# A change to a kernel

A Trainium2 kernel in Tile for eight cores. Each change is traced through the code before it is run; then its result is given, and at the end why.

## The inputs

From the reference program:

~~~python
D_MODEL = 2048
BATCH = 1
SEQ = 256
DEPTH = 2
HEAD_DIM = 128
N_HEADS = D_MODEL // HEAD_DIM
N_SB_HEADS = N_HEADS // 2
N_FOX_HEADS = N_HEADS - N_SB_HEADS
Q_BLOCK = 128
POOL_WINDOWS = (2, 4, 8, 16)
N_POOL_GROUPS = len(POOL_WINDOWS)
POOL_GROUP = D_MODEL // N_POOL_GROUPS
D_FF = ((int(8 * D_MODEL / 3) + 255) // 256) * 256
CONV_WIDTH = 3
N_MOD = 6
EPS = 1e-6
N_ATTN_LAYERS = (DEPTH + 1) // 2
N_POOL_LAYERS = DEPTH // 2
kernel_name = "stickbreak_fox_pool_convffn_adaln"
_drawn_inputs = setup_float32
def setup_float32(seed: int = 0) -> dict:
    key = jax.random.key(0)
    ks = jax.random.split(key, 16)
    n = jax.random.normal
    D, F2 = D_MODEL, 2 * D_FF
    return {
        "x": n(ks[0], (BATCH, SEQ, D), jnp.float32),
        "c": n(ks[1], (BATCH, D), jnp.float32),
        "w_mod": n(ks[2], (DEPTH, D, N_MOD * D), jnp.float32) * (0.5 * D ** -0.5),
        "b_mod": n(ks[3], (DEPTH, N_MOD * D), jnp.float32) * 0.02,
        "norm_gain": 1.0 + 0.1 * n(ks[4], (DEPTH, 2, D), jnp.float32),
        "w_attn_in": n(ks[5], (N_ATTN_LAYERS, D, 3 * D + N_FOX_HEADS), jnp.float32) * D ** -0.5,
        "b_forget": jax.random.uniform(ks[6], (N_ATTN_LAYERS, N_FOX_HEADS), jnp.float32, 1.0, 4.0),
        "w_attn_out": n(ks[7], (N_ATTN_LAYERS, D, D), jnp.float32) * D ** -0.5,
        "w_pool": n(ks[8], (N_POOL_LAYERS, N_POOL_GROUPS, POOL_GROUP, POOL_GROUP), jnp.float32) * POOL_GROUP ** -0.5,
        "pool_scale": 1.0 + 0.1 * n(ks[9], (N_POOL_LAYERS, D), jnp.float32),
        "w_up": n(ks[10], (DEPTH, D, F2), jnp.float32) * D ** -0.5,
        "conv_w": n(ks[11], (DEPTH, CONV_WIDTH, F2), jnp.float32) * CONV_WIDTH ** -0.5,
        "conv_b": n(ks[12], (DEPTH, F2), jnp.float32) * 0.02,
        "w_down": n(ks[13], (DEPTH, D_FF, D), jnp.float32) * D_FF ** -0.5,
        "final_gain": 1.0 + 0.1 * n(ks[14], (D,), jnp.float32),
    }
def setup_float32(seed=0):
    import zlib
    import numpy as np
    out = dict(_drawn_inputs(seed))
    spreads = {}
    factors = {'conv_b': 7.199}
    for name, (base, spread) in spreads.items():
        noise = np.random.default_rng([zlib.crc32(name.encode()), seed]).standard_normal(out[name].shape)
        drawn = base * np.exp(spread * noise) if base else spread * noise
        out[name] = __import__('jax').numpy.asarray(drawn.astype(out[name].dtype))
    for name, factor in factors.items():
        out[name] = (out[name] * factor).astype(out[name].dtype)
    return out
def setup_inputs():
    return {k: jnp.asarray(v).astype(jnp.bfloat16) for k, v in setup_float32(0).items()}
~~~

## The kernel

This version passes the check below.

~~~python
import ml_dtypes
import numpy as np
from concourse import bass, mybir
F32 = mybir.dt.float32
BF = mybir.dt.bfloat16
ACT = mybir.ActivationFunctionType
OP = mybir.AluOpType
AX = mybir.AxisListType
GROUPS = [list(range(8))]
D = 2048
KT = 16
FF = 5632
HID = 704
C0 = 384
C1 = HID - C0
EPS = 1e-6
NEG = -1e30
DEPTH_IN_FLIGHT = 3
WM = 6
UP_ORDER = (0, 1, 2, 5, 3, 4)
def input_shard_spec():
    eight = ("core_a", "core_b", "hbm")
    return {
        "x": (None, None, eight),
        "w_attn_out": (None, None, eight),
        "w_pool": (None, ("core_a", "core_b"), None, "hbm"),
        "w_down": (None, eight, None),
    }
def _tables():
    i = np.arange(128)
    bf = ml_dtypes.bfloat16
    common = np.zeros((128, 3, 128), np.float32)
    common[:, 0] = np.eye(128)
    common[:, 1] = np.where(i[:, None] >= i[None, :], NEG, 0.0)
    common[:, 2] = np.where(i[None, :] > i[:, None], NEG, 0.0)
    upper = np.where(i[:, None] >= i[None, :], -1.0, 0.0).astype(np.float32)
    band = np.zeros((8, 128, 3, 128), np.float32)
    per = np.zeros((8, 128, 8 + 256 + 128), np.float32)
    sel = np.zeros((8, 8, 256), np.float32)
    t = np.arange(256)
    for r in range(8):
        w = (2, 4, 8, 16)[r // 2]
        lag = i[None, :] - i[:, None]
        inside = ((lag >= 0) & (lag < w)).astype(np.float32)
        band[r, :, 0] = inside - np.diag(np.minimum(i + 1, w))
        band[r, :, 1] = inside - w * np.eye(128)
        band[r, :, 2] = ((lag + 128 >= 0) & (lag + 128 < w)).astype(np.float32)
        stick = 1.0 if r < 4 else 0.0
        per[r, :, 0] = 1.0 - stick
        per[r, :, 1] = 0.0 if r < 4 else NEG
        per[r, :, 2 + r // 2] = 1.0
        per[r, :, 8:264] = 1.0 / np.minimum(t + 1, w)
        per[r, :, 264:] = upper
        for h in range(2):
            sel[r, 2 * (r % 4) + h, h * 128 : h * 128 + 128] = 1.0
    return common.astype(bf), per, band.astype(bf), sel
def kernel(tc, ins, outs):
    nc = tc.nc
    out = outs[0]
    with (
        tc.sbuf_pool(name="cst", bufs=1) as cst,
        tc.sbuf_pool(name="wts", bufs=1) as wts,
        tc.sbuf_pool(name="tmp", bufs=2) as tmp,
        tc.psum_pool(name="psm", bufs=2) as psm,
        tc.manual_schedule(engines={mybir.EngineType.PE, mybir.EngineType.Activation, mybir.EngineType.DVE, mybir.EngineType.Pool}),
    ):
        common_np, fl_np, band_np, sel_np = _tables()
        t_common = nc.inline_tensor(common_np, "t_common")
        t_fl = nc.inline_tensor(fl_np, "t_fl")
        t_band = nc.inline_tensor(band_np, "t_band")
        t_sel = nc.inline_tensor(sel_np, "t_sel")
        nc.scalar.preload_act_table_set("natural_log_exp_and_others")
        pid = nc.sync.partition_id()
        pid_a = nc.scalar.partition_id()
        pid_g = nc.gpsimd.partition_id()
        pid_t = nc.tensor.partition_id()
        spare = ["ms"]
        def ps(tag, dt=F32, whole=False):
            tag = "ms" if whole and tag == "dn" else {"dn": "ms", "ms": spare[0]}.get(tag, tag)
            bufs = 4
            return psm.tile([128, 512 if dt == F32 else 1024], dt, tag=tag, bufs=bufs, name=f"ps_{tag}")
        bulk = []
        def load(dst, src, behind=None):
            ins_ = nc.sync.dma_start(out=dst, in_=src)
            if behind is not None:
                tc.add_manual_dep(
                    ins_.ins,
                    behind.ins.name,
                    mybir.DependencyInfo(mybir.DependencyClass.Sync, mybir.DependencyReason.SCHED_ONLY),
                    reason="let the exchange go first",
                )
            bulk.append(ins_)
            if len(bulk) > DEPTH_IN_FLIGHT:
                tc.add_manual_dep(
                    ins_.ins,
                    bulk[-1 - DEPTH_IN_FLIGHT].ins.name,
                    mybir.DependencyInfo(mybir.DependencyClass.Sync, mybir.DependencyReason.SCHED_ONLY),
                    reason="pace",
                )
            return ins_
        w_mod = [ins["w_mod"][l].rearrange("(k p) c -> p k c", p=128) for l in range(2)]
        def load_mod(l, j, behind=None):
            parts = []
            for q in range(2):
                w = wts.tile([128, 8, 256], BF, tag="wm", bufs=WM, name="wm")[:]
                load(w, w_mod[l][:, q * 8 : q * 8 + 8, bass.ds(pid * 256 + j * D, 256)], behind)
                parts.append(w)
            return parts
        x_tok = cst.tile([128, 2, 256], BF, name="x_tok")
        nc.scalar.dma_start(out=x_tok[:], in_=ins["x"][0].rearrange("(b p) c -> p b c", p=128))
        common = cst.tile([128, 3, 128], BF, name="common")
        nc.scalar.dma_start(out=common[:], in_=t_common[:])
        c_rows = cst.tile([16, 128], BF, name="c_rows")
        nc.scalar.dma_start(out=c_rows[:], in_=ins["c"][0, :].rearrange("(k p) -> k p", p=128))
        vec_rows = cst.tile([16, 256], BF, name="vec_rows")
        late_rows = cst.tile([2, 256], BF, name="late_rows")
        own_a = pid_a * 256
        nc.scalar.dma_start(
            out=vec_rows[0:12, :], in_=ins["b_mod"].rearrange("l (j c) -> (l j) c", c=D)[:, bass.ds(own_a, 256)]
        )
        nc.scalar.dma_start(
            out=vec_rows[12:16, :], in_=ins["norm_gain"].rearrange("l n c -> (l n) c")[:, bass.ds(own_a, 256)]
        )
        ident = common[:, 0, :]
        mask_s = common[:, 1, :]
        mask_f = common[:, 2, :]
        wm01 = load_mod(0, 1)
        wm00 = load_mod(0, 0)
        mean_w = cst.tile([128, 1], BF, name="mean_w")
        nc.vector.memset(mean_w[:], 1.0 / D)
        ones8 = cst.tile([8, 128], F32, name="ones8")
        nc.vector.memset(ones8[:], 1.0)
        neg_ones = cst.tile([128, 128], F32, name="neg_ones")
        nc.vector.memset(neg_ones[:], -1.0)
        eps_t = cst.tile([128, 1], F32, name="eps_t")
        nc.vector.memset(eps_t[:], EPS)
        one_t = cst.tile([128, 1], F32, name="one_t")
        nc.vector.memset(one_t[:], 1.0)
        class Block:
            def __init__(self, bufs, cut=1):
                n = len(bufs) * cut
                self.cm = tc.collective(replica_groups=GROUPS, shared_outs=[b[:] for b in bufs], sems=n)
                self.cc = self.cm.__enter__()
                size = 8 * 264 // cut
                self.bufs = bufs if cut == 1 else [b[:, i * size : i * size + size] for b in bufs for i in range(cut)]
                self.n = 0
            def send(self, dst, src, **pattern):
                recv = self.cc.sems[self.n]
                self.n += 1
                inc = self.cc.remote_dma_broadcast_einops(dst, src, remote_sem=recv, **pattern)
                self.cc.wait_inc(recv, inc, acquire=[dst])
                return dst
            def gather(self, src, width):
                flat = self.bufs[self.n][:, 0 : 8 * width]
                words = flat.bitcast(F32).rearrange("p (r f) -> p r f", r=8)
                self.send(words, src.bitcast(F32), repeat="R p f -> S p R f")
                return flat.rearrange("p (r f) -> p r f", r=8)
            def alltoall(self, src, width=256):
                g = self.bufs[self.n][:, 0 : 8 * width].rearrange("p (r f) -> p r f", r=8)
                return self.send(g, src, rearrange="R p S f -> S p R f")
            def close(self):
                assert self.n == len(self.bufs)
                self.cm.__exit__(None, None, None)
        def gx(n):
            return [tmp.tile([128, 8 * 264], BF, tag="gx", bufs=8, name=f"gx{i}") for i in range(n)]
        ss_all = cst.tile([128, 8, 2], F32, name="ss_all")
        blk = Block([ss_all, *gx(2)])
        ss = cst.tile([128, 2], F32, name="ss")
        for b in range(2):
            sq0 = tmp.tile([128, 256], F32, tag="ws", name="sq0", bufs=1)
            nc.scalar.activation(sq0[:], x_tok[:, b, :], ACT.Square, scale=float(D) ** -0.5, accum_out=ss[:, b : b + 1])
        blk.send(ss_all[:], ss[:], repeat="R p t -> S p R t")
        with tc.issue_after(blk.cc.last_trigger.ins):
            nc.gpsimd.dma_start(out=late_rows[0:1, :], in_=ins["pool_scale"][:, bass.ds(pid_g * 256, 256)])
            nc.gpsimd.dma_start(out=late_rows[1:2, :], in_=ins["pool_scale"][:, bass.ds(pid_g * 256, 256)])
            final_row = cst.tile([128, 256], BF, name="final_row")
            nc.gpsimd.dma_start(
                out=final_row[:],
                in_=ins["final_gain"][bass.ds(pid_g * 256, 256)].rearrange("(o c) -> o c", o=1).to_broadcast([128, 256]),
            )
            fl = cst.tile([128, 392], F32, name="fl")
            nc.gpsimd.dma_start(out=fl[:], in_=t_fl[bass.ds(pid_g, 1)].rearrange("a p f -> (a p) f"))
            sel = cst.tile([8, 256], F32, name="sel")
            nc.gpsimd.dma_start(out=sel[:], in_=t_sel[bass.ds(pid_g, 1)].rearrange("a p f -> (a p) f"))
            bfor = cst.tile([8, 1], BF, name="bfor")
            nc.gpsimd.dma_start(out=bfor[:], in_=ins["b_forget"][0, :].rearrange("(h o) -> h o", o=1))
            wf = cst.tile([128, KT, 8], BF, name="wf")
            nc.gpsimd.dma_start(
                out=wf[:], in_=ins["w_attn_in"][0][:, 3 * D : 3 * D + 8].rearrange("(k p) c -> p k c", p=128)
            )
            cv_rows = wts.tile([8, 2, HID], BF, tag="wmix", name="cv_rows")
            for src, row, n in ((ins["conv_w"].rearrange("l t c -> (l t) c"), 0, 6), (ins["conv_b"], 6, 2)):
                nc.gpsimd.dma_start(
                    out=cv_rows[row : row + n], in_=src.rearrange("a (s c) -> a s c", s=2)[:, :, bass.ds(pid_g * HID, HID)]
                )
            band = cst.tile([128, 3, 128], BF, name="band")
            nc.gpsimd.dma_start(out=band[:], in_=t_band[bass.ds(pid_g, 1)].rearrange("a p b f -> (a p) b f"))
            wd0 = wts.tile([128, 6 * D], BF, tag="wd0", bufs=1, name="wdn")
            nc.gpsimd.memset(wd0[64:128, 5 * D :], 0.0)
        not_stick = fl[:, 0:1]
        stick_bias = fl[:, 1:2]
        inv_count = fl[:, 8:264]
        upper = fl[:, 264:392]
        x = cst.tile([128, 2, 256], F32, name="x")
        px = ps("ms", BF)
        for b in range(2):
            for k in range(2):
                nc.tensor.transpose(
                    px[:, k * 256 + b * 128 : k * 256 + b * 128 + 128], x_tok[:, b, k * 128 : k * 128 + 128], ident
                )
        nc.vector.tensor_copy(x[:], px[:, 0:512].rearrange("p (k t) -> p k t", k=2))
        pv = ps("ms", BF)
        nc.tensor.transpose(pv[:, 36:52], c_rows[:], ident[0:16, 0:16])
        cvec = cst.tile([128, 16], F32, name="cvec")
        nc.vector.tensor_copy(cvec[:], pv[:, 36:52])
        cond = cst.tile([128, 16], BF, name="cond")
        ce = tmp.tile([128, 16], F32, name="ce", bufs=1)
        nc.scalar.activation(ce[:], cvec[:], ACT.Exp, scale=-1.0)
        nc.vector.tensor_scalar(ce[:], ce[:], 1.0, None, OP.add)
        nc.vector.reciprocal(ce[:], ce[:])
        nc.vector.tensor_tensor(cond[:], cvec[:], ce[:], OP.mult)
        def columns(rows, n, name):
            pv2 = ps("ms", BF)
            for k in range(2):
                nc.tensor.transpose(pv2[:, k * n : k * n + n], rows[:, k * 128 : k * 128 + 128], ident[0:n, 0:n])
            v = cst.tile([128, 2, n], F32, name=name)
            nc.vector.tensor_copy(v[:], pv2[:, 0 : 2 * n].rearrange("p (k v) -> p k v", k=2))
            return v
        def do_mod(l, j, parts):
            pm = ps("ms")
            for mt in range(2):
                for k in range(KT):
                    nc.tensor.matmul(
                        pm[:, mt : mt + 1],
                        parts[k // 8][:, k % 8, mt * 128 : mt * 128 + 128],
                        cond[:, k : k + 1],
                        start=(k == 0),
                        stop=(k == KT - 1),
                    )
            if not vec_box:
                vec_box.append(columns(vec_rows, 16, "vec"))
            vec = vec_box[0]
            res = cst.tile([128, 2], F32, name=f"mod{l}{j}")
            nc.vector.tensor_tensor(res[:], pm[:, 0:2], vec[:, :, l * 6 + j], OP.add)
            return res
        def mod(l, j):
            return do_mod(l, j, load_mod(l, j))
        def gain_of(l, n, sc):
            vec = vec_box[0]
            res = cst.tile([128, 2], F32, name=f"gain{l}{n}")
            nc.vector.scalar_tensor_tensor(res[:], sc[:], 1.0, vec[:, :, 12 + l * 2 + n], OP.add, OP.mult)
            return res
        def minus(v, name):
            res = cst.tile([128, 2], F32, name=name)
            nc.vector.tensor_scalar(res[:], v[:], -1.0, None, OP.mult)
            return res
        def half_of(t, hf):
            return t[:, :, hf * 128 : hf * 128 + 128]
        big = wts.tile([128, 6 * D], BF, tag="shared", bufs=1, name="wqkv")
        wqkv = big[:].rearrange("p (j k c) -> p j k c", j=3, k=KT)
        w_in = ins["w_attn_in"][0].rearrange("(k p) c -> p k c", p=128)
        def load_qkv(j, behind=None):
            for q in range(2):
                load(
                    wqkv[:, j, q * 8 : q * 8 + 8, :],
                    w_in[:, q * 8 : q * 8 + 8, bass.ds(pid * 256 + j * D, 256)],
                    behind,
                )
        load_qkv(0)
        vec_box = []
        gain = gain_of(0, 0, do_mod(0, 1, wm01))
        ssum = cst.tile([128, 2], F32, name="ssum0")
        nc.vector.tensor_reduce(ssum[:], ss_all[:].rearrange("p r t -> p t r"), axis=AX.X, op=OP.add)
        diag0 = tmp.tile([128, 2, 128], F32, tag="ws", name="diag0", bufs=1)
        for b in range(2):
            nc.vector.tensor_scalar(diag0[:, b, :], ident, ssum[:, b : b + 1], None, OP.mult)
        p2 = ps("ms")
        nc.tensor.matmul(p2[:, 0:256], neg_ones[:], diag0[:].rearrange("p b t -> p (b t)"), start=True, stop=True)
        rstd = cst.tile([128, 256], F32, name="rstd")
        nc.scalar.activation(rstd[:], p2[:, 0:256], ACT.Ln, bias=eps_t[:], scale=-1.0)
        nc.scalar.activation(rstd[:], rstd[:], ACT.Exp, scale=-0.5)
        sh = do_mod(0, 0, wm00)
        hh = {}
        for hf in range(2):
            tok = slice(hf * 128, hf * 128 + 128)
            xn = tmp.tile([128, 2, 128], F32, tag="part", name="xn")
            nc.vector.tensor_tensor(
                xn[:], half_of(x, hf), rstd[:, tok].unsqueeze(1).to_broadcast([128, 2, 128]), OP.mult
            )
            h = tmp.tile([128, 2, 128], BF, tag="sq", name="h")
            for k in range(2):
                last = nc.vector.tensor_scalar(
                    h[:, k, :], xn[:, k, :], gain[:, k : k + 1], sh[:, k : k + 1], OP.mult, OP.add
                )
            g = blk.gather(h[:].rearrange("p k t -> p (k t)"), 256)
            hh[hf] = g.rearrange("p r (k t) -> p (r k) t", k=2)
        blk.close()
        load_qkv(1, last)
        load_qkv(2)
        wm02 = load_mod(0, 2)
        wm04 = load_mod(0, 4)
        k_sb = cst.tile([128, 2, 256], BF, name="k_sb")
        v_sb = cst.tile([128, 2, 256], BF, name="v_sb")
        neg_f = cst.tile([8, 256], F32, name="neg_f")
        bfor32 = cst.tile([8, 1], F32, name="bfor32")
        nc.vector.tensor_copy(bfor32[:], bfor[:])
        ident32 = cst.tile([128, 128], F32, name="ident32")
        nc.vector.tensor_copy(ident32[:], ident)
        cv_mix = cst.tile([8, 128], BF, name="cv_mix")
        for s in range(2):
            nc.vector.tensor_copy(cv_mix[:, s * 64 : s * 64 + 64], cv_rows[:, s, 640:704])
        def softplus(dst, z, shape):
            a = tmp.tile(shape, F32, tag="spa", name=f"spa{shape[0]}", bufs=1)
            nc.scalar.activation(a[:], z, ACT.Abs)
            nc.scalar.activation(a[:], a[:], ACT.Exp, scale=-1.0)
            nc.scalar.activation(a[:], a[:], ACT.Ln, bias=one_t[0 : shape[0], :])
            nc.vector.scalar_tensor_tensor(dst, z, 0.0, a[:], OP.max, OP.add)
        blk = Block(gx(4))
        oo = {}
        def values(hf):
            h = hh[hf]
            pvv = ps("up")
            for k in range(KT):
                nc.tensor.matmul(
                    pvv[:, 0:256], h[:, k, :], wqkv[:, 2, k, :], start=(k == 0), stop=(k == KT - 1)
                )
            nc.vector.tensor_copy(v_sb[:, hf, :], pvv[:, 0:256])
        def attention(hf):
            h = hh[hf]
            nk = hf + 1
            n = 2 * nk * 128
            nkk = nk * 128
            q_sb = tmp.tile([128, 2, 128], BF, name="q_sb")
            def project(j):
                pq = ps("up")
                for hd in range(2):
                    for k in range(KT):
                        nc.tensor.matmul(
                            pq[:, hd * 128 : hd * 128 + 128],
                            wqkv[:, j, k, hd * 128 : hd * 128 + 128],
                            h[:, k, :],
                            start=(k == 0),
                            stop=(k == KT - 1),
                        )
                return pq[:, 0:256].rearrange("p (h t) -> p h t", h=2)
            nc.scalar.activation(q_sb[:], project(0), ACT.Copy, scale=128.0**-0.5)
            yield
            pf = ps("ms")
            for k in range(KT):
                nc.tensor.matmul(pf[0:8, 0:128], wf[:, k, :], h[:, k, :], start=(k == 0), stop=(k == KT - 1))
            zn = tmp.tile([8, 128], F32, tag="y0", name="zn")
            nc.vector.tensor_scalar(zn[:], pf[0:8, 0:128], bfor32[:], -1.0, OP.add, OP.mult)
            spf = tmp.tile([8, 128], F32, tag="y1", name="spf")
            softplus(spf[:], zn[:], [8, 128])
            nc.vector.tensor_tensor_scan(
                neg_f[:, hf * 128 : hf * 128 + 128],
                ones8[:],
                spf[:],
                0.0 if hf == 0 else neg_f[:, 127:128],
                OP.mult,
                OP.add,
            )
            yield
            nc.vector.tensor_copy(half_of(k_sb, hf), project(1))
            yield
            def scores(p, sp4):
                for hd in range(2):
                    for kb in range(nk):
                        dst = p[:, (hd * nk + kb) * 128 : (hd * nk + kb) * 128 + 128]
                        nc.tensor.matmul(
                            dst,
                            k_sb[:, hd, kb * 128 : kb * 128 + 128],
                            q_sb[:, hd, :],
                            start=True,
                            stop=(sp4 is None and kb < hf),
                        )
                        if kb == hf:
                            nc.tensor.matmul(dst, ident, mask_s, start=False, stop=(sp4 is None))
                        if sp4 is not None:
                            if kb + 1 < nk:
                                nc.tensor.matmul(dst, neg_ones[:], sp4[:, hd, kb + 1, :], start=False, stop=False)
                            nc.tensor.matmul(dst, upper[:], sp4[:, hd, kb, :], start=False, stop=True)
            zs = ps("ms")
            scores(zs, None)
            lg = ps("ms")
            for hd in range(2):
                dst = lg[:, hd * nkk : hd * nkk + nkk]
                nc.tensor.matmul(dst, q_sb[:, hd, :], k_sb[:, hd, 0:nkk], start=True, stop=False)
                nc.tensor.matmul(dst, sel[:, hd * 128 : hd * 128 + 128], neg_f[:, 0:nkk], start=False, stop=False)
                nc.tensor.matmul(dst[:, hf * 128 : hf * 128 + 128], ident, mask_f, start=False, stop=True)
            sp = tmp.tile([128, n], F32, tag="part", name=f"sp{hf}")
            softplus(sp[:], zs[:, 0:n], [128, n])
            mx = tmp.tile([128, 2], F32, name="mx")
            nc.vector.tensor_reduce(mx[:], lg[:, 0:n].rearrange("p (h k) -> p h k", h=2), axis=AX.X, op=OP.max)
            nc.vector.tensor_scalar(mx[:], mx[:], -1.0, None, OP.mult)
            pe = tmp.tile([128, n], F32, tag="part", name=f"pe{hf}")
            sm = tmp.tile([128, 2], F32, name="sm")
            for hd in range(2):
                nc.scalar.activation(
                    pe[:, hd * nkk : hd * nkk + nkk],
                    lg[:, hd * nkk : hd * nkk + nkk],
                    ACT.Exp,
                    bias=mx[:, hd : hd + 1],
                    accum_out=sm[:, hd : hd + 1],
                )
            nc.vector.reciprocal(sm[:], sm[:])
            nc.vector.tensor_scalar(sm[:], sm[:], not_stick, None, OP.mult)
            pn = tmp.tile([128, n], BF, tag="pn", name=f"pn{hf}", bufs=1)
            for hd in range(2):
                nc.vector.tensor_scalar(
                    pn[:, hd * nkk : hd * nkk + nkk], pe[:, hd * nkk : hd * nkk + nkk], sm[:, hd : hd + 1], None, OP.mult
                )
            yield
            zr = ps("ms")
            scores(zr, sp[:].rearrange("p (h b t) -> p h b t", h=2, b=nk))
            ws = tmp.tile([128, n], BF, tag="ws", name=f"ws{hf}", bufs=1)
            nc.scalar.activation(ws[:], zr[:, 0:n], ACT.Exp, bias=stick_bias)
            yield
            pt = ps("ms", BF)
            for i in range(2 * nk):
                nc.tensor.transpose(pt[:, i * 128 : i * 128 + 128], pn[:, i * 128 : i * 128 + 128], ident)
            wfx = tmp.tile([128, n], BF, tag="wfx", name=f"wfx{hf}", bufs=1)
            nc.vector.tensor_copy(wfx[:], pt[:, 0:n])
            yield
            po = ps("up")
            for hd in range(2):
                dst = po[:, hd * 128 : hd * 128 + 128]
                mm = [(w, kb) for w in (ws, wfx) for kb in range(nk)]
                for i, (w, kb) in enumerate(mm):
                    nc.tensor.matmul(
                        dst,
                        v_sb[:, kb, hd * 128 : hd * 128 + 128],
                        w[:, (hd * nk + kb) * 128 : (hd * nk + kb) * 128 + 128],
                        start=(i == 0),
                        stop=(i == len(mm) - 1),
                    )
            o = tmp.tile([128, 256], BF, tag="sq", name="o")
            nc.vector.tensor_copy(o[:], po[:, 0:256])
            oo[hf] = blk.gather(o[:], 256).rearrange("p r (k t) -> p (r k) t", k=2)
        def step(gen, n=1):
            for _ in range(n):
                next(gen, None)
        wm03 = load_mod(0, 3)
        wo = wts.tile([128, KT, 256], BF, tag="wo", name="wo")
        w_out = ins["w_attn_out"][0].rearrange("(k p) c -> p k c", p=128)
        for q in range(2):
            load(wo[:, q * 8 : q * 8 + 8, :], w_out[:, q * 8 : q * 8 + 8, :])
        def tap(l, t, mt):
            c = mt * 8 + (l * 3 + t if t < 3 else 6 + l)
            return cvv[:, c : c + 1]
        def residual(hf, p, g):
            for k in range(2):
                xv = x[:, k, hf * 128 : hf * 128 + 128]
                nc.vector.scalar_tensor_tensor(xv, p[:, k * 128 : k * 128 + 128], g[:, k : k + 1], xv, OP.mult, OP.add)
        def squares(hf, aside=False):
            sq = tmp.tile([128, 2, 128], BF, name="sq")
            if aside:
                nc.gpsimd.tensor_tensor(sq[:], half_of(x, hf), half_of(x, hf), OP.mult)
            else:
                nc.scalar.activation(sq[:], half_of(x, hf), ACT.Square)
            return sq
        def mean_square(sq):
            p1 = ps("ms")
            for k in range(2):
                nc.tensor.matmul(p1[:, 0:1], sq[:, k, :], mean_w[:], start=(k == 0), stop=(k == 1))
            return p1[:, 0:1]
        halo = {}
        sent = []
        def send_norm(hf, gain, width, front=None, aside=False):
            w = 2 * width + 2
            sq = squares(hf, aside)
            pay = tmp.tile([128, 264], BF, name="payload", bufs=3)
            for k in range(2):
                nc.vector.tensor_scalar(
                    pay[:, k * width + width - 128 : k * width + width],
                    x[:, k, hf * 128 : hf * 128 + 128],
                    gain[:, k : k + 1],
                    None,
                    OP.mult,
                )
            if front is not None:
                v = pay[:, 0:260].rearrange("p (k t) -> p k t", k=2)
                nc.vector.tensor_copy(v[:, :, 0:2], front)
                halo[hf] = v[:, :, 128:130]
            yield
            sent.append(nc.vector.tensor_copy(pay[:, 2 * width : w].bitcast(F32), mean_square(sq)))
            yield blk.gather(pay[:, 0:w], w), w
        def sum_squares(g, w, n=1):
            g32 = g.rearrange("p r f -> p (r f)").bitcast(F32).rearrange("p (r f) -> p r f", r=8)
            s = tmp.tile([128, 1], F32, name="ssum")
            nc.vector.tensor_reduce(s[:], g32[:, :, w // 2 - n : w // 2], axis=AX.XY, op=OP.add)
            return s
        rs = {}
        def send_ffn(hf, gain, nsh, aside=False):
            front = halo[0] if hf else nsh[:].unsqueeze(2).to_broadcast([128, 2, 2])
            yield from send_norm(hf, gain, 130, front, aside)
        def recv_ffn(l, hf, sent, dest, shared=(3, 6)):
            g, w = sent
            if hf == 0:
                rs[l] = tmp.tile([128, 258], F32, name="rs", bufs=1)
                nc.vector.memset(rs[l][:, 0:2], 1.0)
            s = sum_squares(g, w)
            diag = tmp.tile([128, 128], F32, name="diag", bufs=1)
            nc.vector.tensor_scalar(diag[:], ident, s[:], None, OP.mult)
            yield
            p = ps("ms")
            nc.tensor.matmul(p[:, 0:128], neg_ones[:], diag[:], start=True, stop=True)
            r = rs[l][:, 2 + hf * 128 : 130 + hf * 128]
            nc.scalar.activation(r, p[:, 0:128], ACT.Ln, bias=eps_t[:], scale=-1.0)
            nc.scalar.activation(r, r, ACT.Exp, scale=-0.5)
            lo = 2 if hf == 0 else 0
            scale = rs[l][:, hf * 128 + lo : hf * 128 + 130].unsqueeze(1).to_broadcast([128, 2, 130 - lo])
            for r in range(8):
                v = g[:, r, 0:260].rearrange("p (k t) -> p k t", k=2)[:, :, lo:130]
                (nc.gpsimd if r in shared else nc.vector).tensor_tensor(v, v, scale, OP.mult)
            dest[hf] = lambda k: g[:, k // 2, (k % 2) * 130 : (k % 2) * 130 + 130]
            yield
        def load_up(l, c, split=8, behind=None):
            w = ins["w_up"][l].rearrange("(k p) c -> p k c", p=128)
            lo, n = ((0, C0), (C0, C1))[c]
            ts = []
            for b in range(2):
                t = wts.tile([128, 16 * n], BF, tag=f"wup{c}", bufs=2, name="wup")
                t = t[:].rearrange("p (k s c) -> p k s c", k=8, s=2)
                ts.append(t)
            jobs = [(b, q, s) for b in range(2) for q in range(2) for s in range(2)]
            def run(some, behind):
                for b, q, s in some:
                    k = b * 8 + q * 4
                    load(
                        ts[b][:, q * 4 : q * 4 + 4, s, :],
                        w[:, k : k + 4, bass.ds(pid * HID + s * FF + lo, n)],
                        behind,
                    )
            run(jobs[:split], behind)
            return ts, lambda behind: run(jobs[split:], behind)
        def mix_up(chunks, other):
            mix = wts.tile([128, KT, 128], BF, tag="wmix", bufs=1, name="wmix")
            chunks.append(mix)
            for b in range(2):
                for s in range(2):
                    (other if b == 1 and s == 1 else nc.gpsimd).tensor_copy(
                        mix[:, b * 8 : b * 8 + 8, s * 64 : s * 64 + 64], chunks[1][b][:, :, s, 256:320]
                    )
                yield
        def load_down(l, t, groups=range(4), behind=None):
            v = t[:].rearrange("p (k c) -> p k c", k=6)
            src = ins["w_down"][l]
            for g in groups:
                c = slice(g * 512, g * 512 + 512)
                load(v[:, 0:5, c], src[0:640, c].rearrange("(k p) c -> p k c", p=128), behind)
                if g == 0:
                    load(v[0:64, 5, :], src[640:704, :])
            return v
        cbias = cst.tile([128, 2, 11], F32, name="cbias")
        def up_proj(hf, h, w, cv, act):
            def mm(dst, lhs, ks):
                for k in ks:
                    nc.tensor.matmul(dst, lhs(k), h(k), start=(k == 0), stop=(k == KT - 1))
            def cols(s, mt):
                c, lo = (0, mt * 128) if mt < 3 else (1, mt * 128 - C0)
                return lambda k: w[c][k // 8][:, k % 8, s, lo : lo + 128]
            class Conv:
                def __init__(self, lhs, mt, name):
                    self.lhs, self.mt, self.name = lhs, mt, name
                    self.p = None
                def start(self):
                    self.p = ps("up")
                    mm(self.p[:, 0:130], self.lhs, range(8))
                def newest(self):
                    if self.p is None:
                        self.start()
                    p = self.p
                    mm(p[:, 0:130], self.lhs, range(8, KT))
                    self.y = tmp.tile([128, 128], F32, name=self.name)
                    mt = self.mt
                    bias = cbias[:, cv, mt : mt + 1]
                    if hf == 0:
                        nc.vector.scalar_tensor_tensor(
                            bias, p[:, 0:1], nws[:, cv, mt : mt + 1], tap(cv, 3, mt), OP.mult, OP.add
                        )
                    nc.scalar.activation(self.y[:], p[:, 2:130], ACT.Identity, bias=bias, scale=tap(cv, 2, mt))
                def older(self, t):
                    y = self.y[:]
                    nc.vector.scalar_tensor_tensor(
                        y, self.p[:, t : t + 128], tap(cv, t, self.mt), y, OP.mult, OP.add
                    )
            class Unit:
                def __init__(self, mt):
                    self.mt, self.n = mt, 128
                    if mt == 5:
                        self.n = 64
                        self.convs = [Conv(lambda k: w[2][:, k, :], 10, "y0")]
                    else:
                        self.convs = [Conv(cols(1, mt), 5 + mt, "y1"), Conv(cols(0, mt), mt, "y0")]
                def split(self):
                    y = self.convs[0].y
                    if self.mt == 5:
                        yg = tmp.tile([64, 128], F32, name="yg64", bufs=1)
                        nc.vector.tensor_copy(yg[:], y[64:128, :])
                        y = yg
                    self.yg = y[:]
                def exp_ln(self):
                    self.e = tmp.tile([128, 128], F32, name="sig")[0 : self.n, :]
                    nc.scalar.activation(self.e, self.yg, ACT.Exp, scale=-1.0)
                    nc.scalar.activation(self.e, self.e, ACT.Ln, bias=one_t[0 : self.n, :])
                def sigmoid(self):
                    nc.scalar.activation(self.e, self.e, ACT.Exp, scale=-1.0)
                def times(self):
                    self.ya = self.convs[-1].y[0 : self.n, :]
                    nc.vector.tensor_tensor(self.ya, self.ya, self.yg, OP.mult)
                def store(self):
                    nc.vector.tensor_tensor(act[0 : self.n, self.mt, :], self.ya, self.e, OP.mult)
            order = UP_ORDER
            units = [Unit(mt) for mt in order]
            steps = [(u, s) for u in units for s in range(len(u.convs))]
            dve_fill = [[] for _ in range(len(steps) + 3)]
            act_fill = [[] for _ in range(len(steps) + 3)]
            first = 0
            for u in units[:-1]:
                j = first + len(u.convs) - 1
                act_fill[first + 1].append(u.exp_ln)
                act_fill[first + 2].append(u.sigmoid)
                dve_fill[j + 1].append(u.times)
                dve_fill[first + 3].append(u.store)
                first = j + 1
            final = units[-1]
            before = None
            mixing = mix_up(w, (nc.gpsimd, nc.vector)[cv]) if hf == 0 else None
            for i, (u, s) in enumerate(steps):
                if hf == 0 and i in ((0, 1), (2, 6))[cv]:
                    next(mixing)
                cv_now = u.convs[s]
                if hf == 0 and cv == 1 and i == 6:
                    for ua, sa in steps[6:9]:
                        ua.convs[sa].start()
                cv_now.newest()
                if u is final:
                    yield
                if before is not None:
                    ub, sb = before
                    ub.convs[sb].older(0)
                    if sb == 0:
                        ub.split()
                for f in dve_fill[i]:
                    f()
                cv_now.older(1)
                for f in act_fill[i]:
                    f()
                before = (u, s)
                if u is final and s == 0:
                    for f in dve_fill[i + 1]:
                        f()
                    dve_fill[i + 1] = []
                    cv_now.older(0)
                    u.split()
                    before = None
                if u is final and s == 1:
                    u.exp_ln()
                    u.sigmoid()
                    cv_now.older(0)
                    u.times()
                    u.store()
                yield
        evac = []
        def down_proj(hf, act, w, lead=6, cut=False):
            spare[0] = "up"
            part = tmp.tile([128, KT, 128], BF, tag="part", name="part")
            order = UP_ORDER
            sizes = (3, 3, 2, 3, 3, 2) if cut else (3, 3, 3, 3, 2, 2)
            groups = list(zip(("dn",) * 4 + ("up",) * 2, sizes))
            halves = []
            def mm(p, i, m, ks):
                if cut:
                    m = m % 8 * 2 + m // 8
                for k in ks:
                    nc.tensor.matmul(
                        p[:, i * 128 : i * 128 + 128],
                        w[:, k, m * 128 : m * 128 + 128],
                        act[:, k, :],
                        start=(k == order[0]),
                        stop=(k == order[-1]),
                    )
            opened = []
            m = 0
            for tag, n in groups:
                opened.append((ps(tag, whole=True), m, n))
                m += n
            for p, m, n in opened[:lead]:
                mm(p, 0, m, order[:-1])
            yield
            for g, (p, m, n) in enumerate(opened):
                mm(p, 0, m, order[-1:] if g < lead else order)
                for i in range(1, n):
                    mm(p, i, m + i, order)
                view = part[:, m : m + n, :].rearrange("p m t -> p (m t)")
                if g == 5:
                    evac.append(nc.scalar.copy(view, p[:, 0:256]))
                elif g % 2 == 0:
                    nc.scalar.copy(view, p[:, 0 : n * 128])
                else:
                    nc.vector.tensor_copy(view, p[:, 0 : n * 128])
                if cut and g in (2, 5):
                    halves.append(blk.alltoall(part[:, m + n - 8 : m + n, :], 128))
                if g < 5:
                    yield
            yield halves if cut else blk.alltoall(part[:].rearrange("p (s k) t -> p s (k t)", k=2))
        def reduce_own(rcv):
            p = ps("ms")
            for r in range(8):
                nc.tensor.matmul(p[:, 0:256], ident, rcv[:, r, :], start=(r == 0), stop=(r == 7))
            return p
        def weave(main, side):
            result = None
            for i, got in enumerate(main):
                result = got
                for gen in side.get(i, ()):
                    next(gen, None)
            return result
        def once(fn):
            fn()
            yield
        def up_act(hf, h, wup, cv, side):
            spare[0] = "ms"
            act = tmp.tile([128, 6, 128], BF, name="act")
            nc.gpsimd.memset(act[64:128, 5, :], 0.0)
            weave(up_proj(hf, h, wup, cv, act), side)
            return act
        def attn_out(hf):
            p = ps("dn")
            for mt in range(2):
                for k in range(KT):
                    nc.tensor.matmul(
                        p[:, mt * 128 : mt * 128 + 128],
                        wo[:, k, mt * 128 : mt * 128 + 128],
                        oo[hf][:, k, :],
                        start=(k == 0),
                        stop=(k == KT - 1),
                    )
            residual(hf, p, g1)
        wup0 = [load_up(0, 0)[0], load_up(0, 1)[0]]
        wdn0 = load_down(0, wd0)
        qa, qb = attention(0), attention(1)
        for gen in (qa, qb, qa, qa, qb, qa):
            step(gen)
        values(0)
        step(qa)
        step(qb)
        step(qa, 2)
        late = columns(late_rows, 2, "late")
        pc = ps("ms", BF)
        for mt in range(11):
            row = cv_rows[:, mt // 5, mt % 5 * 128 : mt % 5 * 128 + 128] if mt < 10 else cv_mix[:]
            nc.tensor.transpose(pc[:, mt * 8 : mt * 8 + 8], row, ident[0:8, 0:8])
        cvv = cst.tile([128, 88], F32, name="cvv")
        nc.vector.tensor_copy(cvv[:], pc[:, 0:88])
        cv3 = cvv[:].rearrange("p (m v) -> p m v", v=8)
        nws = cst.tile([128, 2, 11], F32, name="nws")
        for l in range(2):
            nc.vector.scalar_tensor_tensor(
                nws[:, l, :], cv3[:, :, l * 3], -1.0, cv3[:, :, l * 3 + 1], OP.mult, OP.subtract
            )
            nc.vector.tensor_tensor(nws[:, l, :], nws[:, l, :], cv3[:, :, l * 3 + 2], OP.subtract)
        step(qb)
        g1 = do_mod(0, 2, wm02)
        h0 = {}
        hh0, hh1 = {}, {}
        attn_out(0)
        gain2 = gain_of(0, 1, do_mod(0, 4, wm04))
        nsh2 = minus(do_mod(0, 3, wm03), "nsh2")
        f0a = send_ffn(0, gain2, nsh2)
        next(f0a)
        h0[0] = next(f0a)
        step(qb, 2)
        first = recv_ffn(0, 0, h0[0], hh0)
        step(first)
        values(1)
        step(qb)
        step(first)
        def second_half():
            attn_out(1)
            f0b = send_ffn(1, gain2, nsh2)
            next(f0b)
            yield
            h0[1] = next(f0b)
            blk.close()
            yield
            yield from recv_ffn(0, 1, h0[1], hh0, range(8))
        wm05 = load_mod(0, 5)
        wm11 = load_mod(1, 1)
        wm12 = load_mod(1, 2)
        wpc = wts.tile([128, 4, 256], BF, name="wpc")
        load(wpc[:], ins["w_pool"][0, 0].rearrange("(k p) c -> p k c", p=128))
        p_tok = cst.tile([128, 2, 256], BF, name="p_tok")
        h1 = {}
        rcv = {}
        mods = {}
        def between(hf):
            residual(hf, reduce_own(rcv[hf]), mods["g2"])
            parcel = send_norm(hf, mods["gainp"], 128, None, hf == 0)
            next(parcel)
            yield
            g, w = next(parcel)
            yield
            s = sum_squares(g, w)
            nc.scalar.activation(s[:], s[:], ACT.Ln, bias=eps_t[:])
            nc.scalar.activation(s[:], s[:], ACT.Exp, scale=-0.5)
            yield
            p = ps("ms")
            pair = pid_t & 6
            for k in range(4):
                nc.tensor.matmul(
                    p[:, 0:256],
                    g[:, bass.ds(pair + k // 2, 1), (k % 2) * 128 : (k % 2) * 128 + 128].rearrange("p o f -> p (o f)"),
                    wpc[:, k, :],
                    start=(k == 0),
                    stop=(k == 3),
                )
            nc.scalar.activation(p_tok[:, hf, :], p[:, 0:256], ACT.Copy, scale=s[:])
            yield
            pd = ps("ms")
            for k in range(2):
                dst = pd[:, k * 128 : k * 128 + 128]
                ch = slice(k * 128, k * 128 + 128)
                if hf == 1:
                    nc.tensor.matmul(dst, p_tok[:, 0, ch], band[:, 2, :], start=True, stop=False)
                nc.tensor.matmul(dst, p_tok[:, hf, ch], band[:, hf, :], start=(hf == 0), stop=True)
            d = tmp.tile([128, 256], F32, tag="ws", name="d", bufs=1)
            nc.vector.tensor_tensor(
                d[:].rearrange("p (k t) -> p k t", k=2),
                pd[:, 0:256].rearrange("p (k t) -> p k t", k=2),
                inv_count[:, hf * 128 : hf * 128 + 128].unsqueeze(1).to_broadcast([128, 2, 128]),
                OP.mult,
            )
            residual(hf, d, mods["gp"])
            parcel = send_ffn(hf, mods["gain3"], mods["nsh3"], True)
            next(parcel)
            yield
            h1[hf] = next(parcel)
            yield
        parts = {}
        def mod05():
            mods["g2"] = do_mod(0, 5, wm05)
            parts["14"] = load_mod(1, 4)
        def mod11():
            mods["gainp"] = gain_of(1, 0, do_mod(1, 1, wm11))
        def mod12():
            mods["gp"] = cst.tile([128, 2], F32, name="gp")
            nc.vector.tensor_tensor(mods["gp"][:], do_mod(1, 2, wm12)[:], late[:, :, 0], OP.mult)
        def mod14():
            mods["gain3"] = gain_of(1, 1, do_mod(1, 4, parts["14"]))
        def mod13():
            mods["nsh3"] = minus(do_mod(1, 3, parts["13"]), "nsh3")
        def mod15():
            g4 = do_mod(1, 5, parts["15"])
            mods["diag4"] = cst.tile([128, 2, 128], BF, name="diag4")
            for k in range(2):
                nc.vector.tensor_scalar(mods["diag4"][:, k, :], ident, g4[:, k : k + 1], None, OP.mult)
        wup1 = []
        rest_up = []
        def up1_first():
            ts, rest = load_up(1, 0, 6)
            wup1.append(ts)
            rest_up.append(rest)
        second = second_half()
        wd1 = wts.tile([128, 6 * D], BF, tag="shared", bufs=1, name="wdn")
        def clear():
            nc.gpsimd.memset(wd1[64:128, 5 * D :], 0.0)
        act = up_act(0, hh0[0], wup0, 0, {0: [once(clear)], 1: [second], 3: [second]})
        blk = Block(gx(6))
        rcv[0] = weave(down_proj(0, act, wdn0, 2), {1: [second], 2: [second, once(mod05)], 4: [once(mod11)]})
        parts["13"] = load_mod(1, 3, evac[-1])
        ga = between(0)
        act = up_act(
            1,
            hh0[1],
            wup0,
            0,
            {
                0: [once(mod12)],
                2: [ga],
                3: [once(mod14), ga, once(lambda: load_down(1, wd1, range(1), sent[-1]))],
                5: [once(mod13), once(up1_first), ga],
                6: [ga],
                7: [ga],
                9: [ga],
            },
        )
        rest_up[0](sent[-1])
        wup1.append(load_up(1, 1)[0])
        first = recv_ffn(1, 0, h1[0], hh1)
        rcv[1] = weave(down_proj(1, act, wdn0), {3: [first], 4: [first]})
        gb = between(1)
        def last_loads():
            parts["wdn1"] = load_down(1, wd1, range(1, 4), sent[-1])
            parts["15"] = load_mod(1, 5)
        blk_bufs = []
        def last_block():
            nonlocal blk
            blk.close()
            blk_bufs.extend(gx(4))
            blk = Block(blk_bufs, 2)
        act = up_act(0, hh1[0], wup1, 1, {2: [gb], 4: [gb, once(last_loads)], 6: [gb], 7: [gb], 8: [gb], 11: [gb]})
        wdn1 = parts["wdn1"]
        def finish(hf):
            both = blk_bufs[2 * hf + 1]
            banks = []
            for k in range(2):
                banks.append(ps("ms"))
                nc.tensor.matmul(
                    banks[k][:, 0:128], x[:, k, hf * 128 : hf * 128 + 128], ident32[:], start=True, stop=False
                )
            for k in range(2):
                for r in range(8):
                    nc.tensor.matmul(
                        banks[k][:, 0:128], rcv[hf][k][:, r, :], mods["diag4"][:, k, :], start=False, stop=(r == 7)
                    )
                pay = tmp.tile([128, 264], BF, name="payload", bufs=3)
                sq = tmp.tile([128, 128], F32, tag="sq", name="sqf")
                nc.scalar.activation(
                    sq[:],
                    banks[k][:, 0:128],
                    ACT.Square,
                    scale=float(D) ** -0.5,
                    accum_out=pay[:, 128:130].bitcast(F32),
                )
                ch = slice(k * 128, k * 128 + 128)
                nc.vector.tensor_tensor(pay[:, 0:128], banks[k][:, 0:128], final_row[:, ch], OP.mult)
                blk.gather(pay[:, 0:130], 130)
            yield
            s = tmp.tile([128, 1], F32, name="ssum")
            nc.vector.tensor_reduce(
                s[:].unsqueeze(2),
                both[:].bitcast(F32).rearrange("p (k w) -> p k w", k=2)[:, :, 0:520]
                .rearrange("p k (r f) -> p k r f", r=8)[:, :, :, 64],
                axis=AX.XY,
                op=OP.add,
            )
            g = both[:].rearrange("p (k w) -> p k w", k=2)[:, :, 0:1040].rearrange("p k (r f) -> p r k f", r=8)
            nc.scalar.activation(s[:], s[:], ACT.Ln, bias=eps_t[:])
            nc.scalar.activation(s[:], s[:], ACT.Exp, scale=-0.5)
            res = tmp.tile([128, 8, 256], BF, tag="part", name="res")
            def write(lo, hi, engine):
                rows = out[0, hf * 128 : hf * 128 + 128, lo * 256 : hi * 256]
                engine.dma_start(out=rows, in_=res[:, lo:hi, :].rearrange("p r f -> p (r f)"))
            split = res[:].rearrange("p r (k f) -> p r k f", k=2)
            nc.scalar.activation(split[:, 6:8], g[:, 6:8, :, 0:128], ACT.Copy, scale=s[:])
            write(6, 8, nc.scalar)
            for lo in (0, 2, 4):
                nc.vector.tensor_scalar(split[:, lo : lo + 2], g[:, lo : lo + 2, :, 0:128], s[:], None, OP.mult)
                write(lo, lo + 2, nc.sync)
            yield
        def second_recv():
            last_block()
            yield
            yield from recv_ffn(1, 1, h1[1], hh1)
        second = second_recv()
        rcv[0] = weave(down_proj(0, act, wdn1, cut=True), {0: [second], 3: [second], 4: [second]})
        fa = finish(0)
        act = up_act(1, hh1[1], wup1, 1, {3: [once(mod15)], 4: [fa]})
        rcv[1] = weave(down_proj(1, act, wdn1, cut=True), {0: [fa]})
        fb = finish(1)
        step(fb, 2)
        blk.close()
~~~

## The check

Each version is built for the chip and then run in the instruction-level simulator with its race detector on. The run must end, and the outputs must be finite and agree with the reference within bounds. A version can fail by a data race, a semaphore race, a deadlock, NaN or inf, wrong values, a read of memory that it has not written, or a refusal by the build. The simulator fills memory that was never written with NaN and refuses most reads of bytes that still belong to an earlier tile. Tile gives a tile its slot at its first write; tiles of one tag take their slots in the order in which the code first writes them, while other ready work may be reordered; a deadlock over slots is found when the kernel is built.

## Change 1, to the kernel above

~~~diff
--- before.py
+++ after.py
@@ -17,7 +17,7 @@
 NEG = -1e30
 DEPTH_IN_FLIGHT = 3
 WM = 6
-UP_ORDER = (0, 1, 2, 5, 3, 4)
+UP_ORDER = (0, 1, 2, 3, 5, 4)
 def input_shard_spec():
     eight = ("core_a", "core_b", "hbm")
     return {
@@ -656,6 +656,8 @@
                     u.split()
                     before = None
                 if u is final and s == 1:
+                    for f in dve_fill[i + 1]:
+                        f()
                     u.exp_ln()
                     u.sigmoid()
                     cv_now.older(0)
~~~

### Trace

1. Hunk 1: `UP_ORDER` becomes (0, 1, 2, 3, 5, 4). It feeds `units`, `steps`, both fill lists, `steps[6:9]`, and `order` in `down_proj`; it touches tags `y0`, `y1`, `sig`, `yg64`, PSUM tag `up`, and the columns of `act`. Hunk 2: in the `u is final and s == 1` branch the entries of `dve_fill[i + 1]` are run before the final unit's `exp_ln`.

2. Step table. Units 0, 1, 2 keep steps 0-1, 2-3, 4-5. Unit 3 has steps 6 and 7, unit 5 has step 8, unit 4 (final) has 9 and 10. There are still 11 steps, so the lists have 14 entries and the yield indices used by `weave` (0 to 12) do not move.

3. Fills by `first` and `j`.
 - Unit 2 (first 4, j 5): exp_ln 5, sigmoid 6, times 6, store 7.
 - Unit 3 (first 6, j 7): exp_ln 7, sigmoid 8, times 8, store 9.
 - Unit 5 (first 8, j 8): exp_ln 9, sigmoid 10, times 9, store 11.
 
 Index 11 is never reached by `for f in dve_fill[i]`, since i ends at 10. Is unit 5's store lost? At i = 10 the new loop reads `dve_fill[11]`, which holds exactly that store, so `act[0:64, 5, :]` is written once.

4. Are unit 5's inputs ready? At i = 8, `newest` and `older(1)` write its y0. At i = 9, `before` is (u5, 0): `older(0)`, then `split` copies partitions 64-127 into `yg64`. Next `dve_fill[9]` runs unit 3's store and unit 5's times, and `act_fill[9]` runs exp_ln on `yg`. At i = 10, `act_fill[10]` runs sigmoid before the added loop. Every operand of the store precedes it in the code, and both its inputs start at partition 0.

5. Unit 3: at i = 7, `older(0)` on the gate, split, exp_ln; at i = 8, `older(0)` on its value half, times, sigmoid; at i = 9, store. Its sigmoid is therefore issued a step before the store reads `e`. Unit 4 at i = 9 finds `dve_fill[10]` empty, and no entry is called twice.

6. Could a slot wait cross the engine order? y0 has two slots, written at steps 1, 3, 5, 7, 8, 10. Step 8 needs unit 2's slot: its last reader is the store at 7. Step 10 needs unit 3's: store at 9. y1 is written at 0, 2, 4, 6, 9; step 9 needs unit 2's, last read by times at 6. `sig` is written at 1, 3, 5, 7, 9 and in step 10; step 9 needs unit 2's (store 7), and unit 4 needs unit 3's (store 9). The single `yg64` slot has one use per projection. Every release comes earlier in the code than the write needing it, so no slot cycle forms.

7. PSUM tag `up`, four slots. With cv = 1, hf = 0, i = 6, `start()` opens steps 6, 7, 8 while step 5's bank still awaits `older(0)`: four live. Step 9 reuses step 5's bank, read for the last time at i = 6. Step 10 reuses step 6's, finished at i = 7.

8. Does the early start read unwritten weights? Steps 6 and 7 read `w[1][0]`. Step 8 reads `w[2][:, 0:8]`, filled by the first `next(mixing)` at i = 2 (cv = 1). The second half is filled at i = 6, before step 8's `newest`. For cv = 0 the mixing happens at 0 and 1.

9. Weight reuse: `up1_first` at side index 5 rewrites tag `wup0` with layer 1. Its readers are units 0, 1, 2, still steps 0-5, so all precede it. The `wup1` reload follows the whole `up_act`; layer 1's `wmix` write follows the last reader of layer 0's.

10. `down_proj`: `order[0]` is 0 and `order[-1]` is still 4, so `start` and `stop` fall on the first and last matmul of each group. The lead pass runs 0, 1, 2, 3, 5 before its yield. Column 5 is now stored late, but before unit 4's store and before any down matmul in the code; Tile adds that wait. Rows 64-127 come from the memset at the start of `up_act`. Reordering an fp32 sum only alters rounding.

11. Weighing: no fault was found. The riskiest access is unit 5's store into `act[0:64, 5, :]`, which the reordering pushes to index 11; `for f in dve_fill[i + 1]` in the final step closes it, after sigmoid in `act_fill[10]`. The forecast is a pass.

Verdict before the run: it passes the check (chance of passing: 95 in 100).

### Result

The version passed the check.

## Why change 1 passed

A near version read memory that it had not written, or went out of bounds:

~~~text
concourse.bass_interp.WorkerFailure: Worker process crashed during simulation: 1 (exit code 1), 2 (exit code 1), 3 (exit code 1), 4 (exit code 1), 5 (exit code 1), 6 (exit code 1), 7 (exit code 1), 8 (exit code 1)
Worker 1 raised RuntimeError: Attempt to read data for sbuf tensor act_919 (id: 120) accessed memory that's partially uninitialized
(The other workers' errors are in this exception's `raised`, and on stderr.)
~~~

From that version to this one:

~~~diff
--- before.py
+++ after.py
@@ -657,4 +657,6 @@
                     before = None
                 if u is final and s == 1:
+                    for f in dve_fill[i + 1]:
+                        f()
                     u.exp_ln()
                     u.sigmoid()
~~~

The place that could most easily have broken is unit 5's store. With `UP_ORDER = (0, 1, 2, 3, 5, 4)`, unit 5 has one conv at step 8, so `dve_fill[first + 3].append(u.store)` puts it at index 11. The loop over `steps` ends at i = 10. The existing early run of `dve_fill[i + 1]`, at the final unit's `s == 0`, is i = 9 and takes index 10, which is empty. In the old order unit 5 stood at step 6 and stored at 9, and unit 3 stored at 10, so every fill was reached.

The near version lacks the added loop. Its store was never emitted, and of column 5 only `nc.gpsimd.memset(act[64:128, 5, :], 0.0)` was written. `down_proj` multiplies `act[:, k, :]` over all 128 partitions. The message, "act_919 ... accessed memory that's partially uninitialized", names no column. The two versions differ only in the added loop, though, and `dve_fill[11]` holds only unit 5's store, so the unwritten part is partitions 0 to 63 of column 5.

At i = 10 the added `for f in dve_fill[i + 1]` emits the store. Unit 5's `times` ran at 9 and its `sigmoid` at 10 in `act_fill[10]`, both before it in the code. The rule comes from the code and the message: each queued closure must be called once, after the closures whose results it uses.

The trace in hindsight. Step 3 decided it: the recount again gives 11 steps, unit 5's store at index 11, and i ending at 10. Step 4 showed that the store's operands are ready, with sigmoid ahead of the added loop. The passing run settles the doubts of steps 6 to 8 for the build and the simulator: no slot deadlock on `y0`, `y1` or `sig`, four `up` banks sufficing, and no unwritten `wmix` read by the early start. The same schedule on a chip is not run.

To carry over. When units of a software-pipelined loop are reordered, recompute the index of every deferred call and check that the loop or its tail reaches it, above all for a short unit placed next to last.
